# A change to a kernel

A Trainium2 kernel in raw Bass. Each change is traced through the code before it is run; then its result is given, and at the end why.

## The inputs

From the reference program:

~~~python
D_MODEL = 1024
BATCH = 1
SEQ = 1024
DEPTH = 1
GRID_W = 64
CTX_LEN = 256
EPS = 1e-6
ROPE_THETA = 10000.0
Q_BLOCK = 128
BRANCH_WIDTH = D_MODEL // 2
N_BRANCH = 3
DA_HEADS = 4
DA_V_DIM = BRANCH_WIDTH // DA_HEADS
DA_QK_DIM = DA_V_DIM // 2
POOL_WINDOWS = (2, 4, 8, 16)
POOL_GROUPS = 4
POOL_GROUP = BRANCH_WIDTH // POOL_GROUPS
WA_HEAD_DIM = 64
WA_HEADS = BRANCH_WIDTH // WA_HEAD_DIM
WA_KV_HEADS = 2
WA_GROUP = WA_HEADS // WA_KV_HEADS
WA_WINDOW = 128
WA_BLOCK = 128
D_FF = ((8 * D_MODEL + 3 * 256 - 1) // (3 * 256)) * 256
IN_SPLITS = (
    DA_HEADS * 2 * DA_QK_DIM,
    DA_HEADS * 2 * DA_QK_DIM,
    DA_HEADS * DA_V_DIM,
    BRANCH_WIDTH,
    WA_HEADS * WA_HEAD_DIM,
    WA_KV_HEADS * WA_HEAD_DIM,
    WA_KV_HEADS * WA_HEAD_DIM,
    N_BRANCH * D_MODEL,
)
kernel_name = 'hybrid_diffattn_pool_swa_adaln_block'
_drawn_inputs = setup_inputs
def setup_inputs(seed: int = 0) -> dict:
    key = jax.random.key(seed)
    ks = jax.random.split(key, 17)
    def nrm(k, shape, s):
        return jax.random.normal(k, shape, jnp.float32) * s
    return {
        'x': nrm(ks[0], (BATCH, SEQ, D_MODEL), 1.0),
        'c': nrm(ks[1], (BATCH, D_MODEL), 1.0),
        'ctx': nrm(ks[2], (BATCH, CTX_LEN, D_MODEL), 1.0),
        'c_ctx': nrm(ks[3], (D_MODEL,), 1.0),
        'w_ada': nrm(ks[4], (DEPTH, D_MODEL, 6 * D_MODEL), 0.5 * D_MODEL ** -0.5),
        'b_ada': nrm(ks[5], (DEPTH, 6 * D_MODEL), 0.02),
        'norm_g': 1.0 + nrm(ks[6], (DEPTH, 4, D_MODEL), 0.02),
        'w_in': nrm(ks[7], (DEPTH, D_MODEL, IN_WIDTH), D_MODEL ** -0.5),
        'da_lambda': nrm(ks[8], (DEPTH, 4, DA_QK_DIM), 0.1),
        'da_subln_g': 1.0 + nrm(ks[9], (DEPTH, DA_V_DIM), 0.02),
        'pool_w': nrm(ks[10], (DEPTH, POOL_GROUPS, POOL_GROUP, POOL_GROUP), POOL_GROUP ** -0.5),
        'pool_scale': 1.0 + nrm(ks[11], (DEPTH, BRANCH_WIDTH), 0.02),
        'wa_sink': nrm(ks[12], (DEPTH, WA_HEADS), 0.5),
        'w_branch': nrm(ks[13], (DEPTH, N_BRANCH, BRANCH_WIDTH, D_MODEL), BRANCH_WIDTH ** -0.5),
        'w_out': nrm(ks[14], (DEPTH, D_MODEL, D_MODEL), D_MODEL ** -0.5),
        'w_ffn_in': nrm(ks[15], (DEPTH, D_MODEL, 2 * D_FF), D_MODEL ** -0.5),
        'w_ffn_out': nrm(ks[16], (DEPTH, D_FF, D_MODEL), D_FF ** -0.5),
    }
def setup_inputs(seed=0):
    import zlib
    import numpy as np
    out = dict(_drawn_inputs(seed))
    spreads = {}
    factors = {'norm_g': 4.145, 'da_lambda': 5.024, 'da_subln_g': 8.0, 'pool_scale': 8.0, 'wa_sink': 8.0}
    for name, (base, spread) in spreads.items():
        noise = np.random.default_rng([zlib.crc32(name.encode()), seed]).standard_normal(out[name].shape)
        drawn = base * np.exp(spread * noise) if base else spread * noise
        out[name] = jnp.asarray(drawn.astype(out[name].dtype))
    for name, factor in factors.items():
        out[name] = (out[name] * factor).astype(out[name].dtype)
    return out
~~~

## The kernel

This version passes the check below. Parts that the changes do not touch are left out, as marked.

~~~python
import math
from contextlib import ExitStack
import numpy as np
import concourse.bass as bass
from concourse import mybir
F32 = mybir.dt.float32
F32R = mybir.dt.float32r
BF16 = mybir.dt.bfloat16
ALU = mybir.AluOpType
ACT = mybir.ActivationFunctionType
AX = mybir.AxisListType
P = 128
D = 1024
# ... lines 14 to 16 left out
KC = D // P
TL = SEQ // P
TT = TOK // P
HALF = 512
NH = SEQ // HALF
GRID_W = 64
# ... lines 23 to 33 left out
D_FF = ((8 * D + 3 * 256 - 1) // (3 * 256)) * 256
# ... lines 35 to 47 left out
    def __init__(self, eng, sem, base=0):
        self.eng, self.sem, self.base, self.n = eng, sem, base, 0
# ... lines 50 to 65 left out
def overlay(nc, skip, name, shape, dtype=F32, side="left"):
# ... lines 67 to 70 left out
def mixer_in(nc, sem, block, banks, io, keep):
    h_hi, h_lo, ident, neg_lam, sub_g = (keep[n] for n in ("h_hi", "h_lo", "ident", "neg_lam", "sub_g"))
    room = keep["room"][:]
    ADA, ADA_BUFS = 2 * KC, 8
# ... lines 75 to 77 left out
    CH = [range(0, 4), range(4, 8), range(8, 10)]
# ... lines 79 to 81 left out
    before = lambda kinds, p: sum(PAIRS[i] in kinds for i in range(p))
    assert [len(order[k]) for k in "gru"] == [12, 6, 2]
    with ExitStack() as ctx:
        sb = lambda n, s, d=F32: ctx.enter_context(nc.sbuf_tensor(n, s, d))
# ... lines 86 to 88 left out
        xt = [over(4096 * c, f"xt{c}", [P, 4, D]) for c in range(2)]
        xt.append(xt[0])
# ... lines 91 to 95 left out
        v_hi, v_lo = (over(5120 * j, n, [P, KC, 2 * VW], F32R) for j, n in enumerate(("v_hi", "v_lo")))
# ... lines 97 to 105 left out
        junk = z[:].bitcast(BF16)
        t1, u2 = keep["gate_row"][:, 0:HALF], keep["gate_row"][:, HALF:D]
# ... lines 108 to 133 left out
        shift, A = sb("shift", [P, KC, 2]), sb("A", [P, KC, 2])
        lamv, lamp = spare[:, 0:4 * HD].rearrange("p (a d) -> p a d", a=4), spare[:, 256:384].rearrange("p (a d) -> p a d", a=2)
        lamd, scale_b = spare[:, 384:388], spare[:, 392:400]
        rows = spare[0:2, 512:1024].rearrange("p (a n) -> p a n", a=2)
# ... lines 138 to 144 stand in the diff
        e_ready, silu_ready, ada_used, ab_ready = sem("in_e"), sem("in_silu"), sem("in_ada_used"), sem("in_ab")
# ... lines 146 to 152 stand in the diff
        kh_ready, kl_ready, kc_done, kc_hi, kc_lo = (sem(f"in_{n}") for n in ("kh", "kl", "kc_done", "kc_hi", "kc_lo"))
        kc_out = [sem(f"in_kc_out{j}") for j in range(2)]
        kq_done, kq_copied = sem("in_kq_done"), sem("in_kq_copied")
        t1_sum, t3_sum, t2_sum, t4_sum = (sem(f"in_{n}_sum") for n in ("t1", "t3", "t2", "t4"))
        cut_hi, cut_lo = ({n: sem(f"in_{n}_{part}") for n in ("T1", "T2", "T3", "T4")} for part in ("hi", "lo"))
        raw_in = [sem(f"pr_raw{j}") for j in range(2)]
        s_ready, w_hi_ready, w_lo_ready, acc_done = sem("pr_s"), sem("pr_w_hi"), sem("pr_w_lo"), sem("pr_acc")
# ... lines 160 to 163 left out
        keep["products"] = (acc_done, NP * PRODUCTS)
# ... lines 165 to 180 left out
            return tiles_of(p)[:1] + (tiles_of(p - 1)[1:] if p else [])
        def place(rt):
            if rt == 0:
# ... lines 184 to 189 stand in the diff
            xv = io["x"].rearrange("(t p) d -> p t d", p=P)
            cv = io["ctx"].rearrange("(t p) d -> p t d", p=P)
            for i in range(ADA):
                if i >= ADA_BUFS:
                    sp.wait_ge(ada_used, i - ADA_BUFS + 1)
                sp.dma_start(ada[i % ADA_BUFS], io["w_ada"][i // 2 + KC * (i % 2)]).then_inc(ada_in[i % ADA_BUFS], 16)
                if i == 3:
                    for dst, src in ((ident[:], io["ident"]), (ada_b[:], io["b_adaT"]), (norm_g[:], io["norm_gT"]),
# ... lines 198 to 213 stand in the diff
                  .then_inc(v_out[t % 2], 16)
            def load_k(j):
                src = io["w_kw"] if j == 4 else io["w_pairs"][j, 1]
# ... lines 217 to 256 left out
            for p in range(NP):
# ... lines 258 to 267 left out
                if p in LATE:
                    done = 4 * LATE.index(p)
# ... lines 270 to 296 left out
        def _(pe):
            def transposes(u):
                c, k = UN[u]
                pe.wait_ge(xn_ready, CH[c][-1] + 1)
                if u >= 2:
                    pe.wait_ge(full_ready, u - 1)
                for j in range(len(CH[c])):
                    mm = pe.transpose(banks[4 + u % 2][:, j * P:(j + 1) * P], xt[c][:, j, k * P:(k + 1) * P], ident[:])
                mm.then_inc(turned, 1)
            def turn_rows(k):
                pe.wait_ge(row_ready, k + 1)
# ... lines 308 to 314 stand in the diff
                    pe.wait_ge(ab_ready, 2 * (k - 3))
                for i in (2 * k, 2 * k + 1):
                    if i in BETWEEN:
                        transposes(BETWEEN[i])
# ... lines 319 to 321 left out
                                       start=(kk == 0), stop=(kk == KC - 1))
                    mm.then_inc(ada_used, 1)
                if k == 1:
# ... lines 325 to 332 stand in the diff
                                  [(v_hi[:, k, n * VW:(n + 1) * VW], v_lo[:, k, n * VW:(n + 1) * VW])
                                   for n in range(2)], k == 0, k == KC - 1)
                if k == KC - 1:
# ... lines 336 to 367 left out
            for n in (1, 0):
                pe.wait_ge(kc_lo, 3 - n)
                tok = slice(n * HALF, (n + 1) * HALF)
# ... lines 371 to 376 left out
            for p in range(NP):
                for i in range(PRODUCTS):
# ... lines 379 to 394 left out
                    mm.then_inc(acc_done, 1)
        def source(p, i):
            left, right = raw[p % 2]
            return (left[:, 0:KH], right[:, 0:KH], s3[:], left[:, KH:KC], left[:, 0:KH], left[:, KH:KC], right[:, KH:KC])[i]
# ... lines 399 to 414 stand in the diff
                c, k = UN[u]
                w, i = len(CH[c]) * P, c // 2
                act.wait_ge(turned, u + 1)
                if c == 0:
                    act.wait_ge(ab_ready, 2 * k + 2)
                if u == 8:
                    act.wait_ge(ada_used, ADA)
# ... lines 422 to 449 left out
                act.wait_ge(cut_lo["T4"], KH)
                act.activation(xr[0][:, n * HALF:(n + 1) * HALF], banks[6 - n], ACT.Copy).then_inc(kq_copied, 1)
            act.wait_ge(cond_in, 16)
# ... lines 453 to 472 stand in the diff
            values(2)
            for u in range(10, 16):
                modulate(u)
# ... lines 476 to 492 left out
            def weight_hi(p, i):
# ... lines 494 to 497 left out
                if p:
                    act.wait_ge(acc_done, (p - 1) * PRODUCTS + i + 1)
# ... lines 500 to 532 left out
            def first_product(p):
                act.wait_ge(acc_done, p * PRODUCTS + 1)
# ... lines 535 to 540 left out
            def second_product(p):
                act.wait_ge(acc_done, p * PRODUCTS + 2)
# ... lines 543 to 545 left out
            def upper_left(p):
                act.wait_ge(acc_done, p * PRODUCTS + 4)
# ... lines 548 to 562 left out
            def late_products(p):
                if p not in LATE:
                    return
                n = LATE.index(p)
# ... lines 567 to 603 left out
        def low_part(eng, u):
            c, k = UN[u]
            w, t0 = len(CH[c]) * P, CH[c][0] * P
# ... lines 607 to 615 left out
        def _(pool):
# ... lines 617 to 619 left out
            def rope_cos(rt, s):
# ... lines 621 to 629 left out
                pool.tensor_tensor(rot, xr[s], cos, ALU.mult).then_inc(rot_ready, 1)
# ... lines 631 to 662 left out
        def _(v):
            ch = Chain(v, dve)
            def copy_rows(k):
                v.wait_ge(ada_used, 2 * k + 2)
# ... lines 667 to 669 left out
            def modulation(k):
                v.wait_ge(row_turned, k + 1)
                ps = row_bank(k)[:, 2 * P:2 * P + 4]
# ... lines 673 to 682 stand in the diff
                    v.tensor_scalar(xt[c][:, t - a, :], xt[c][:, t - a, :], rs[:, t:t + 1], None, ALU.mult).then_inc(xn_ready, 1)
            def unit(u):
                c, k = UN[u]
                w, t0 = len(CH[c]) * P, CH[c][0] * P
# ... lines 687 to 701 left out
            v.tensor_tensor(silu[:].rearrange("p k c -> p c k"), cond[:], econd[:], ALU.mult).then_inc(silu_ready, 1)
            ch.did(v.tensor_tensor(keep["silu_x"][:], cond[:, 0, :], econd[:, 0, :], ALU.mult))
            v.wait_ge(small_in, 80)
            ch.did(v.tensor_scalar(scale_b, ada_b[:, KC:2 * KC], 1.0, None, ALU.add))
            for i in range(2):
                ins = v.tensor_tensor_reduce(out=lamp[:, i, :], in0=lamv[:, 2 * i, :], in1=lamv[:, 2 * i + 1, :],
                                             scale=1.0, scalar=0.0, op0=ALU.mult, op1=ALU.add,
                                             accum_out=lamd[:, i:i + 1])
            ins.then_inc(lam_dots, 1)
            v.wait_ge(lam_exp, 1)
            ch.did(v.scalar_tensor_tensor(out=neg_lam[:], in0=lamd[:, 3:4], scalar=-LAM_INIT, in1=lamd[:, 2:3],
                                          op0=ALU.add, op1=ALU.subtract))
            ch.link(v.tensor_scalar(sub_g[:], sub_g[:], 1.0 - LAM_INIT, None, ALU.mult))
            def v_weight_lo(k):
                v.wait_ge(vh_ready[k % 2], k // 2 + 1)
                v.tensor_tensor(v_lo[:, k, :], v_raw[:, k, :], v_hi[:, k, :].bitcast(F32), ALU.subtract).then_inc(vl_ready, 1)
            copy_rows(0)
# ... lines 719 to 725 stand in the diff
            copy_rows(6)
            modulation(5)
            unit(1)
# ... lines 729 to 731 left out
            modulation(6)
            v_weight_lo(1)
            modulation(7)
# ... lines 735 to 743 stand in the diff
            k_weight_lo(1)
            for u in range(16, len(UN)):
                unit(u)
            def s13(p):
                left, right = raw[p % 2]
# ... lines 749 to 751 left out
                v.tensor_tensor(s3[:], left[:, 0:KH], right[:, 0:KH], ALU.subtract).then_inc(s_ready, 1)
                v.wait_ge(s_ready, p * 4 + 1)
                v.tensor_tensor(right[:, 0:KH], right[:, 0:KH], right[:, KH:KC], ALU.add).then_inc(s_ready, 1)
            def s2(p):
                left, right = raw[p % 2]
                v.wait_ge(w_lo_ready, p * PRODUCTS + 1)
                v.wait_ge(s_ready, p * 4 + 2)
                v.tensor_tensor(left[:, 0:KH], right[:, 0:KH], left[:, 0:KH], ALU.subtract).then_inc(s_ready, 1)
            def s4(p):
                left, right = raw[p % 2]
                v.wait_ge(w_lo_ready, p * PRODUCTS + 4)
                v.wait_ge(s_ready, p * 4 + 3)
                v.tensor_tensor(left[:, KH:KC], left[:, KH:KC], left[:, 0:KH], ALU.subtract).then_inc(s_ready, 1)
# ... lines 765 to 786 left out
            def read_early(p):
                v.wait_ge(acc_done, p * PRODUCTS + 3)
                v.wait_ge(p5_ready, p + 1)
                v.tensor_tensor(z[:], z[:], banks[4 * (p % 2) + 3], ALU.add).then_inc(z_ready, 1)
            def shared(p):
                v.wait_ge(acc_done, p * PRODUCTS + 5)
# ... lines 793 to 797 left out
            def target(p, row, half):
                if PAIRS[p] == "r":
                    v.wait_ge(rope_out[row], 32 * (before("r", p) + 1 - row))
                    return xr[row][:, half * HALF:(half + 1) * HALF]
                v.wait_ge(ost_out[row], 16 * before("gu", p))
# ... lines 803 to 805 left out
                return ost[:, 2 * row + half, :]
# ... lines 807 to 810 left out
            def upper_right(p):
                v.wait_ge(acc_done, p * PRODUCTS + 6)
                v.tensor_tensor(target(p, 0, 1), u2, banks[4 * (p % 2) + 2], ALU.add).then_inc(c12, 1)
            def lower_left(p):
                v.wait_ge(acc_done, p * PRODUCTS + 7)
# ... lines 816 to 827 left out
            def rope_sin():
                ch.settle()
                ch.did(v.tensor_tensor(sw, sw, sin, ALU.mult))
# ... lines 831 to 837 left out
            def late_sums(p, j, between=lambda: None):
# ... lines 839 to 842 left out
                n = 4 * LATE.index(p) + j
# ... lines 844 to 848 left out
                if j:
                    for a, out in enumerate(outs):
                        v.wait_ge(late_in[j + a], 32 + 17 * (n // 4 + 1))
                        v.tensor_reduce(out, late_w[j + a][:].rearrange("p k n -> p n k"), AX.X, ALU.add).then_inc(late_used, 1)
                    return
                for k in range(KC):
                    if k == 2:
                        between()
                    for a, out in enumerate(outs):
# ... lines 858 to 908 left out
    for part, a in ((0, 0), (1, HD)):
# ... lines 910 to 923 left out
    for dst, a, part in ((k_st, 0, 0), (k_st, HD, 1), (k_sw, 0, 1), (k_sw, HD, 0)):
# ... lines 925 to 927 left out
        for part, a in ((0, 0), (1, HD)):
            src = io["qk"][8 + 2 * kv + n, part].rearrange("(s d) n -> d s n", d=HD)
            sp.dma_start(qs[n][a:a + HD, :, 0:SEQ].bitcast(F32), src[:, :, 0:SEQ]).then_inc(landed, 16)
def diff(nc, sem, block, banks, io, keep):
    psum, ident, neg_lam, o, ss = keep["psum"], keep["ident"], keep["neg_lam"], keep["o"], keep["o_ss"]
# ... lines 933 to 935 left out
    with ExitStack() as ctx:
        sb = lambda n, s, d=F32: ctx.enter_context(nc.sbuf_tensor(n, s, d))
# ... lines 938 to 946 left out
        junk = sb("junk_d", [P, P])
# ... lines 948 to 964 left out
        a_ready, av_done, o_ready, sq_done, dve = sem("da_a"), sem("da_av"), sem("da_o"), sem("da_sq"), sem("da_dve")
# ... lines 966 to 978 left out
        def _(sp):
# ... lines 980 to 1014 left out
            for j in range(2):
                sp.dma_start(keep["stage"][j][:], io["late"][:, j * D:(j + 1) * D]).then_inc(stage_in, 16)
# ... lines 1017 to 1118 left out
        def _(act):
            def exp(i, s):
# ... lines 1121 to 1124 left out
                act.activation(e[i % 2][s][:], psum[:, 3 * s * HALF:3 * s * HALF + TOK], ACT.Exp, scale=SCALE,
                               bias=neg_m[:, i % 2, s:s + 1], accum_out=sums[:, i % 2, s:s + 1]).then_inc(exp_done[s], 1)
# ... lines 1127 to 1152 left out
            def square(t):
                act.wait_ge(o_ready, t + 1)
                act.wait_ge(sq_done, t + 1)
                act.activation(junk[:], o[:, t:t + 1, :].rearrange("p a n -> p (a n)"), ACT.Square,
                               accum_out=ss[:, t:t + 1]).then_inc(sq_done, 1)
            act.sem_inc(sq_done, 1)
# ... lines 1159 to 1181 left out
        def _(v):
            def maximum(ch, i, s):
                v.wait_ge(sc_done[s], i + 1)
                ch.link(v.tensor_reduce(mx[:, s:s + 1], psum[:, 3 * s * HALF:3 * s * HALF + TOK], AX.X, ALU.max))
                v.tensor_scalar(neg_m[:, i % 2, s:s + 1], mx[:, s:s + 1], -SCALE, None, ALU.mult).then_inc(neg_ready[s], 1)
# ... lines 1187 to 1192 left out
            def combine(t):
# ... lines 1194 to 1196 left out
                v.scalar_tensor_tensor(out=a[t % 2][:], in0=e[t % 2][1][:], scalar=c1[:, t % 2:t % 2 + 1],
                                       in1=e[t % 2][0][:], op0=ALU.mult, op1=ALU.add).then_inc(a_ready, 1)
# ... lines 1199 to 1204 left out
            for i in range(STEPS):
# ... lines 1206 to 1212 left out
                if i == TILES:
                    v.wait_ge(const_in, 48)
                    v.tensor_scalar(const["nsink"][:], const["sink"][:], -1.0, None, ALU.mult).then_inc(const_ready, 1)
def load_window_keys(io, sp, kv, dst, w, first, landed):
    k = io["qk"][12]
    for tile, a, part in ((dst[0], 0, 0), (dst[0], HD, 1), (dst[1], 0, 1), (dst[1], HD, 0)):
        sp.dma_start(tile[a:a + HD].bitcast(F32), k[part, kv * HD:(kv + 1) * HD, first:first + w]).then_inc(landed, 16)
def window(nc, sem, block, banks, io, keep):
    psum, ident, y_hi, y_lo = keep["psum"], keep["ident"], keep["y_hi"], keep["y_lo"]
    o_da, ss, sub_g = keep["o"], keep["o_ss"], keep["sub_g"]
# ... lines 1223 to 1230 left out
    with ExitStack() as ctx:
        sb = lambda n, s, d=F32: ctx.enter_context(nc.sbuf_tensor(n, s, d))
# ... lines 1233 to 1248 left out
        one, (bias_t, norm_t, m2) = sb("one", [P, 1]), keep["cond_small"]
        small_in = keep["cond_in"]
# ... lines 1251 to 1260 left out
        ss_ready, root_ready, rms_ready, on_ready, ya_hi_ready = (
            sem(f"wa_{n}") for n in ("ss", "root", "rms", "on", "ya_hi"))
# ... lines 1263 to 1295 left out
        def slot(what, u, part=0):
# ... lines 1297 to 1307 left out
        def _(sp):
# ... lines 1309 to 1317 left out
            for i in range(2):
                sp.dma_start(row_in_sb[2 * i], io["b_ada"][0:1, (2 + 3 * i) * D:(3 + 3 * i) * D].to_broadcast([P, D])).then_inc(rows_in, 16)
                sp.dma_start(row_in_sb[2 * i + 1], io["norm_g"][1 + 2 * i:2 + 2 * i, :].to_broadcast([P, D])).then_inc(rows_in, 16)
# ... lines 1321 to 1471 left out
        def _(act):
            def exp(u, s):
# ... lines 1474 to 1479 left out
                act.activation(e[u % 2][s][:, 0:keys], psum[:, 2 * s * HALF + CTX:2 * s * HALF + CTX + keys], ACT.Exp, scale=SCALE,
                               bias=neg_m[:, u % 2, s:s + 1], accum_out=sums[:, u % 2, s:s + 1]).then_inc(exp_done[s], 1)
# ... lines 1482 to 1520 left out
            for i in range(STEPS):
# ... lines 1522 to 1541 left out
                if i == 3:
                    act.wait_ge(ss_ready, 1)
                    act.activation(ss[:], ss[:], ACT.Sqrt).then_inc(root_ready, 1)
# ... lines 1545 to 1552 left out
        def _(pool):
# ... lines 1554 to 1567 left out
            for g in range(GROUPS):
                if g >= 2:
                    pool.wait_ge(ya_hi_ready, g - 1)
                nc.gpsimd.tensor_tensor(on[g % 2][:], o_da[:, 4 * g:4 * g + 4, :],
                                        ss[:, 4 * g:4 * g + 4].unsqueeze(2).to_broadcast([P, 4, P]), ALU.mult).then_inc(on_ready, 1)
# ... lines 1573 to 1575 left out
        def _(v):
# ... lines 1577 to 1595 left out
            def output(u):
# ... lines 1597 to 1601 left out
                v.tensor_tensor(o[u % 2][:], banks[4 + b][:, 0:P].rearrange("p (s d) -> p s d", s=2),
                                rec[:, u % 4, :].unsqueeze(2).to_broadcast([P, 2, HD]), ALU.mult).then_inc(o_ready, 1)
# ... lines 1604 to 1618 left out
            def da_lo(g):
                b, used = slot("da", g)
                v.wait_ge(ya_hi_ready, g + 1)
                v.scalar_tensor_tensor(out=y_part(y_lo, 0, g), in0=banks[4 + b], scalar=sub_g[:, 0:1],
                                       in1=y_part(y_hi, 0, g).bitcast(F32), op0=ALU.mult, op1=ALU.subtract).then_inc(free[b], 1)
            def pool_lo(g):
                b, used = slot("pool", g)
                v.wait_ge(pooled_ready, g + 1)
                v.scalar_tensor_tensor(out=y_part(y_lo, 1, g), in0=banks[4 + b], scalar=pscale[:, g // NH:g // NH + 1],
                                       in1=y_part(y_hi, 1, g).bitcast(F32), op0=ALU.mult, op1=ALU.subtract).then_inc(free[b], 1)
# ... lines 1629 to 1631 left out
            v.memset(one[:], 1.0).then_inc(one_ready, 1)
            v.wait_ge(const_ready, 3)
            for i in range(STEPS):
                if i - 1 in COND_STEPS:
                    n = COND_STEPS.index(i - 1)
                    b, used = slot("cond", n)
                    v.wait_ge(small_in, 32)
# ... lines 1639 to 1642 left out
                if i - 1 == COND_STEPS[-1]:
                    v.tensor_copy(B2[:], m2[:, 0:KC]).then_inc(cond_done, 1)
                    v.scalar_tensor_tensor(out=A2[:], in0=m2[:, KC:2 * KC], scalar=1.0, in1=norm_t[:, 2, :], op0=ALU.add,
                                           op1=ALU.mult).then_inc(cond_done, 1)
# ... lines 1647 to 1650 left out
                if i == 3:
                    v.wait_ge(*att["squares"])
                    v.tensor_scalar(ss[:], ss[:], 1.0 / DA_V, EPS, ALU.mult, ALU.add).then_inc(ss_ready, 1)
# ... lines 1654 to 1662 left out
                if i == 3:
                    v.wait_ge(root_ready, 1)
                    v.reciprocal(ss[:], ss[:]).then_inc(rms_ready, 1)
# ... lines 1666 to 1698 left out
def merge(nc, sem, block, banks, io, keep):
    y_hi, y_lo, m = keep["y_hi"], keep["y_lo"], keep["m"]
    psum, first, done = keep["psum"], keep["merge_first"], keep["branches"]
    with ExitStack() as ctx:
        sb = lambda n, s, d=F32: ctx.enter_context(nc.sbuf_tensor(n, s, d))
# ... lines 1704 to 1709 left out
        acc_done = first["acc"]
# ... lines 1711 to 1732 left out
        def _(pe):
            first["product"](pe, 2)
            for t in range(1, KC):
                pe.wait_ge(w_lo_ready, t)
                for a, i in enumerate(order(t)):
# ... lines 1738 to 1749 left out
                    mm.then_inc(acc_done, 1)
        @block.scalar
        def _(act):
            act.wait_ge(*done["rows"])
            for t in range(1, KC):
                act.wait_ge(w_in[t % 2], 16 * (t // 2 + 1))
                if t >= 3:
                    act.wait_ge(acc_done, 3 * (t - 1))
# ... lines 1758 to 1767 left out
        def _(v):
            ch = Chain(v, dve)
            for t in range(KC):
                out = m[:, t, :]
                v.wait_ge(g_in[t % 2], 16 * (t // 2 + 1))
                for a, i in enumerate(order(t)):
                    n = 3 * t + a
                    r = n % 4
                    v.wait_ge(acc_done, n + 1)
# ... lines 1777 to 1785 left out
def residual_ffn_in(nc, sem, block, banks, io, keep):
    psum, ident, m, h2, b1_hi, b1_lo = (keep[n] for n in ("psum", "ident", "m", "h2", "b1_hi", "b1_lo"))
    A2, B2, row = keep["A2"], keep["B2"], keep["gate_row"]
# ... lines 1789 to 1792 left out
    with ExitStack() as ctx:
        sb = lambda n, s, d=F32: ctx.enter_context(nc.sbuf_tensor(n, s, d))
        w_in = keep["o_in"] + [sem(f"rs_w_in{j}") for j in range(2, 6)]
        before, passed, m_first = keep["merge"], sem("rs_passed"), sem("rs_m_first")
# ... lines 1797 to 1799 left out
        with ExitStack() as first:
            fb = lambda n, s, d=F32: first.enter_context(nc.sbuf_tensor(n, s, d))
            w_hi, w_lo = fb("o_hi", [P, KC, D], F32R), fb("o_lo", [P, KC, D], F32R)
            x = [fb(f"o_x{j}", [P, D]) for j in range(2)]
            junk, xn = fb("o_junk", [P, D], BF16), fb("o_xn", [P, D])
            ss, rs = fb("o_ss", [P, 2, 2]), fb("o_rs", [P, 2, 2])
        m_hi, m_lo = keep["cut_hi"], keep["cut_lo"]
        w_raw = [w[:] for w in stage] + [keep["o_raw"][:, j, :] for j in range(4)]
        x_in, x_out = ([sem(f"rs_{n}{j}") for j in range(2)] for n in ("x_in", "x_out"))
        w_hi_ready, w_lo_ready, m_hi_ready, m_lo_ready = (sem(f"rs_{n}") for n in ("w_hi", "w_lo", "m_hi", "m_lo"))
        acc_done, ss_ready, mean_ready, root_ready, taken = (sem(f"rs_{n}") for n in ("acc", "ss", "mean", "root", "taken"))
# ... lines 1811 to 1870 left out
        def _(sp):
# ... lines 1872 to 1879 left out
            for t in range(2):
                sp.dma_start(x[t][:], io["x"][t * P:(t + 1) * P, :]).then_inc(x_in[t], 16)
# ... lines 1882 to 1884 left out
            for t in range(TL):
                if t >= 2:
                    sp.wait_ge(x_out[t % 2], 16 * (t // 2))
                    sp.wait_ge(xn_ready, t - 1)
                    sp.dma_start(x[t % 2][:], io["x"][t * P:(t + 1) * P, :]).then_inc(x_in[t % 2], 16)
# ... lines 1890 to 1932 left out
        def _(pe):
# ... lines 1934 to 1953 left out
            for t in range(TL):
# ... lines 1955 to 1973 left out
                mm.then_inc(acc_done, 1)
# ... lines 1975 to 2021 left out
        def _(act):
            def cut_m(t):
                if t >= 2:
                    act.wait_ge(acc_done, t - 1)
                act.activation(m_hi[t % 2][:], m[:, :, t * P:(t + 1) * P], ACT.Copy).then_inc(m_hi_ready, 1)
            def square(t):
                act.wait_ge(acc_done, t + 1)
                if t:
                    act.wait_ge(ss_ready, 2 * t)
                act.activation(junk[:], psum[:, 2 * (t % 2) * HALF:2 * (t % 2 + 1) * HALF], ACT.Square,
                               accum_out=ss[:, t % 2, 0:1]).then_inc(ss_ready, 1)
                act.wait_ge(mean_ready, 2 * t + 1)
                act.activation(rs[:, t % 2, 0:1], ss[:, t % 2, 0:1], ACT.Sqrt).then_inc(root_ready, 1)
            def square_x(t):
                act.wait_ge(x_ready, t + 1)
                act.wait_ge(ss_ready, 2 * t + 1)
                act.activation(junk[:], x[t % 2][:], ACT.Square, accum_out=ss[:, t % 2, 1:2]).then_inc(ss_ready, 1)
                act.wait_ge(mean_ready, 2 * t + 2)
                act.activation(rs[:, t % 2, 1:2], ss[:, t % 2, 1:2], ACT.Sqrt).then_inc(root_ready, 1)
# ... lines 2041 to 2045 left out
            def cut_ff():
                act.wait_ge(acc_done, LAST)
# ... lines 2048 to 2251 left out
        def _(v):
# ... lines 2253 to 2306 left out
            for t in range(TL):
                acc = psum[:, 2 * (t % 2) * HALF:2 * (t % 2 + 1) * HALF]
                root = lambda i: rs[:, t % 2, i:i + 1]
                v.wait_ge(ss_ready, 2 * t + 1)
                v.tensor_scalar(ss[:, t % 2, 0:1], ss[:, t % 2, 0:1], 1.0 / D, EPS, ALU.mult, ALU.add).then_inc(mean_ready, 1)
# ... lines 2312 to 2317 left out
                v.wait_ge(x_in[t % 2], 16 * (t // 2 + 1))
# ... lines 2319 to 2322 left out
                v.tensor_scalar(ss[:, t % 2, 1:2], ss[:, t % 2, 1:2], 1.0 / D, EPS, ALU.mult, ALU.add).then_inc(mean_ready, 1)
# ... lines 2324 to 2326 left out
                v.tensor_scalar(xn[:], x[t % 2][:], root(1), None, ALU.mult).then_inc(xn_ready, 1)
# ... lines 2328 to 2391 left out
            def finish(p, q, ch):
# ... lines 2393 to 2407 left out
                for n, part in enumerate((o[:, 0, :], z[:])):
                    v.wait_ge(silu_ready, p * 2 + n + 1)
                    v.tensor_tensor(o[:, n, :], g[n][:], part, ALU.mult).then_inc(f_ready, 1)
# ... lines 2411 to 2475 left out
def ffn_out_buffers(nc, sem, io, keep):
    SLOT, FIRST = 4 * HALF, KH
    T = TL // 2
    b = {"slots": [overlay(nc, SLOT * j, f"u_slot{j}", [P, 4, HALF], F32R, "right") for j in range(4)]}
    with ExitStack() as ctx:
        sb = lambda n, s, d=F32: ctx.enter_context(nc.sbuf_tensor(n, s, d))
        first = sb("u_first", [P, KC, SEQ])
        b["slots"] += [sb(f"u_slot{j}", [P, 4, HALF], F32R) for j in range(4, RING)]
        b["x"] = [sb(f"u_x{t}", [P, D]) for t in range(T)]
        b["row"] = sb("late_row", [P, D])
        b["high"], b["low"] = sb("u_high", [P, T, D]), sb("u_low", [P, T, D])
        rest, other = sb("u_chain", [P, PRODUCT_STEPS - FIRST, HALF]), sb("u_other", [P, PRODUCT_STEPS, HALF])
        seconds = [sb(f"u_second{n}", [P, HALF])[:] for n in range(SECONDS)]
        b["junk"], b["ss"] = sb("u_junk", [P, D], BF16), sb("u_ss", [P, 12])
# ... lines 2490 to 2518 left out
    def sp_load(sp, s):
# ... lines 2520 to 2527 left out
        for first_step, stored in keep["f_stored"]:
            if s == first_step:
                sp.wait_ge(*stored)
# ... lines 2531 to 2557 left out
    def dve_sum(v, s):
# ... lines 2559 to 2569 left out
        out, left, right = {P1: (chain[j], second, main), P5: (chain[j], main, chain[j]),
                            P3: (other[:, j, :], main, second), P2: (chain[j], main, chain[j])}[i]
        v.tensor_tensor(out, left, right, ALU.subtract).then_inc(b["w_sum_sem"], 1)
    keep["ffn_out"], keep["ffn_out_cuts"] = b, {"sp": sp_load, "act": act_cut, "f": f_cut, "dve": dve_cut, "sum": dve_sum, "second": sp_second}
def ffn_out(nc, sem, block, banks, io, keep):
    T, AHEAD = TL // 2, 4
    end_of = lambda i: (i + 1) * PRODUCT_STEPS - 1
    b, cuts, before = keep["ffn_out"], keep["ffn_out_cuts"], keep["ffn"]
    low, high, x, row, junk, ss = (b[n] for n in ("low", "high", "x", "row", "junk", "ss"))
    acc_k, acc_done = b["acc_k_sem"], b["acc_sem"]
    x_in, row_in = [sem(f"fo_x_in{t}") for t in range(T)], sem("fo_row_in")
    copied, joined = sem("fo_copied"), sem("fo_joined")
    sq_high, weighed, rest_ready = sem("fo_sq_high"), sem("fo_weighed"), sem("fo_rest")
    ss_ready, mean_ready, root_ready, y_ready, out_ready, stored, dve = (
        sem(f"fo_{n}") for n in ("ss", "mean", "root", "y", "out", "stored", "dve"))
# ... lines 2585 to 2590 stand in the diff
        for s in range(SECONDS):
            cuts["second"](sp, s)
        for s in range(6, STEPS):
            cuts["second"](sp, s - SUM_LAG)
# ... lines 2595 to 2597 left out
            if s == 3 * PRODUCT_STEPS:
                for t in range(T):
                    sp.dma_start(x[t][:], io["x_mid"][t]).then_inc(x_in[t], 16)
                sp.dma_start(row[:], io["late_row"].to_broadcast([P, D])).then_inc(row_in, 16)
        for t in range(T):
# ... lines 2603 to 2612 stand in the diff
        ONTO = (P6, P3, P7, P4)
        READ = {P6: (copied, T), P3: (copied, 2 * T), P7: (copied, 3 * T)}
        def tile(i, s, t):
            slot = b["slots"][s % RING]
            at = slice(t * P, (t + 1) * P)
# ... lines 2618 to 2635 left out
        for s in range(STEPS - AHEAD):
            i = s // PRODUCT_STEPS
            ready(s)
            for t in range(T):
# ... lines 2640 to 2642 left out
                if s == end_of(i):
                    mm.then_inc(acc_done, 1)
# ... lines 2645 to 2648 left out
        for t in range(T):
            for s in range(STEPS - AHEAD, STEPS):
                mm = tile(P4, s, t)
            mm.then_inc(acc_done, 1)
    @block.scalar
    def _(act):
        def copies(i, bank, rows, part):
            act.wait_ge(acc_done, T * (i + 1))
            for t in range(T):
                act.activation(part(rows, t), bank[t], ACT.Copy).then_inc(copied, 1)
        def squares(n, rows, ready, count, done):
            for t in range(T):
# ... lines 2661 to 2663 left out
                act.activation(junk[:, 0:n], rows(t), ACT.Square, accum_out=ss[:, (8 if n < D else 0) + t:(9 if n < D else 1) + t])\
                   .then_inc(done, 1)
        for s in range(2, STEPS):
# ... lines 2667 to 2669 left out
            if s == end_of(P1) + RING:
                copies(P1, X, low, left)
            if s == end_of(P5) + RING:
                copies(P5, Y, high, right)
            if s == end_of(P6) + RING:
                copies(P6, X, low, right)
            if s == end_of(P2) + RING + 1:
                squares(D, lambda t: low[:, t, :], joined, T, ss_ready)
            if s == end_of(P2) + RING + 3:
                act.wait_ge(mean_ready, 1)
                act.activation(ss[:, 0:T], ss[:, 0:T], ACT.Sqrt).then_inc(root_ready, 1)
            if s == end_of(P7) + RING:
                squares(HALF, lambda t: right(high, t), joined, 2 * T, sq_high)
        act.wait_ge(sq_high, T)
        for t in range(T):
            n = T + t
            act.wait_ge(acc_done, 6 * T + t + 1)
            act.wait_ge(ss_ready, n)
            act.activation(junk[:, 0:HALF], X[t], ACT.Square, accum_out=ss[:, n:n + 1]).then_inc(ss_ready, 1)
            act.wait_ge(mean_ready, t + 2)
            act.activation(ss[:, n:n + 1], ss[:, n:n + 1], ACT.Sqrt).then_inc(root_ready, 1)
    @block.vector
    def _(v):
        ch = Chain(v, dve)
        def join(i, bank, rows, part):
            v.wait_ge(copied, 3 * T)
            for t in range(T):
                v.wait_ge(acc_done, T * i + t + 1)
                v.tensor_tensor(part(rows, t), bank[t], part(rows, t), ALU.add).then_inc(joined, 1)
        def lower(t):
            v.scalar_tensor_tensor(out=low[:, t, :], in0=low[:, t, :], scalar=ss[:, t:t + 1], in1=row[:], op0=ALU.mult, op1=ALU.mult)\
             .then_inc(y_ready, 1)
        def lower_out(t):
            v.wait_ge(y_ready, t + 1)
            v.wait_ge(x_in[t], 16)
# ... lines 2705 to 2708 left out
        for s in range(2, STEPS):
# ... lines 2710 to 2716 left out
            if s == end_of(P2) + RING:
                join(P2, Y, low, left)
            if s == end_of(P2) + RING + 2:
                v.wait_ge(ss_ready, T)
                v.tensor_scalar(ss[:, 0:T], ss[:, 0:T], 1.0 / D, EPS, ALU.mult, ALU.add).then_inc(mean_ready, 1)
            if s == end_of(P2) + RING + 4:
                v.wait_ge(row_in, 16)
                v.wait_ge(root_ready, 1)
                ch.link(v.reciprocal(ss[:, 0:T], ss[:, 0:T]))
# ... lines 2726 to 2728 left out
            if s == end_of(P7) + RING - 1:
                join(P7, X, high, right)
            if s == end_of(P7) + RING + 2:
                v.wait_ge(sq_high, T)
                v.tensor_scalar(ss[:, 8:12], ss[:, 8:12], 1.0 / D, EPS, ALU.mult, ALU.add).then_inc(rest_ready, 1)
        for t in range(T):
            v.tensor_tensor(right(high, t), right(high, t), row[:, HALF:D], ALU.mult).then_inc(weighed, 1)
        v.wait_ge(rest_ready, 1)
# ... lines 2737 to 2751 stand in the diff
    row = np.repeat(np.arange(rows, dtype=f), GRID_W)
    col = np.tile(np.arange(GRID_W, dtype=f), rows)
    n_freq = HD // 4
    inv = (f(ROPE_THETA) ** (-np.arange(n_freq, dtype=f) / f(n_freq))).astype(f)
    ang = np.concatenate([row[:, None] * inv, col[:, None] * inv], axis=-1).astype(f)
# ... lines 2757 to 2793 left out
SCRATCH = {"qk": [13, 2, P, TOK], "u": [BC, P, SEQ], "late": [P, 2 * D], "vals": [DA_HEADS + 1, TT, P, P],
           "gates": [3, KC, P, SEQ], "f": [FC, P, SEQ], "fs": [FC // 2, P, 4, HALF], "x_mid": [TL, P, D], "late_row": [1, D]}
def program(nc, io, upto=99):
    with ExitStack() as ctx:
        lasting = lambda name: ctx.enter_context(nc.semaphore(name))
        taken = []
        def sem(name):
            taken.append(nc.alloc_semaphore(name=name))
            return taken[-1]
        tensor = lambda stack, n, s, d=F32, side="left": stack.enter_context(nc.sbuf_tensor(n, s, d, side=side))
        psum = ctx.enter_context(nc.psum_tensor("psum", [P, 8 * HALF], F32))
        banks = [psum[:, i * HALF:(i + 1) * HALF] for i in range(8)]
        keep = {"psum": psum, "silu_x": tensor(ctx, "silu_x", [P, KC]), "ident": tensor(ctx, "ident", [P, P]),
                "neg_lam": tensor(ctx, "neg_lam", [P, 1]), "sub_g": tensor(ctx, "sub_g_sb", [P, 1]),
                "gate_row": tensor(ctx, "gate_row", [P, D]),
# ... lines 2809 to 2823 left out
        both = ctx.enter_context(ExitStack())
# ... lines 2825 to 2833 left out
        keep["stage"] = [tensor(ctx, f"stage{j}", [P, D]) for j in range(2)]
        keep["late_rows"] = tensor(attention, "late_rows", [P, 2 * D], F32, "right")
# ... lines 2836 to 2845 left out
        keep["o_raw"] = overlay(nc, 2 * BC * SEQ + 2 * 3 * BC * P, "o_raw", [P, 4, D])
# ... lines 2847 to 2853 left out
        if True:
            keep["b_raw"] = [tensor(ys, f"b_raw{j}", [P, 3, BC, P]) for j in range(2)]
            for j, part in enumerate(("hi", "lo")):
                if j == 0:
                    keep["rows"] = overlay(nc, 0, "rows", [P, 4, D])
                    keep["early"] = overlay(nc, 4 * D, "early", [P, 2 * D])
# ... lines 2860 to 2902 left out
~~~

## The check

Each version is built for the chip and then run in the instruction-level simulator with its race detector on. The run must end, and the outputs must be finite and agree with the reference within bounds. A version can fail by a data race, a semaphore race, a deadlock, NaN or inf, wrong values, a read of memory that it has not written, or a refusal by the build. The simulator fills memory that was never written with NaN and refuses most reads of bytes that still belong to an earlier tile. The race detector takes semaphore waits and drains, with what follows from them, as order. Queue order serves between TensorE's matmuls and transposes, except in the row-tile case below; on another engine it does not order a compute instruction's write after an earlier compute instruction's read, whatever the distance. It also counts as data races, when nothing orders them, two engines on one PSUM bank and 32-partition quadrant, reads included; two matmuls from different row tiles of one tiling mode into one bank and quadrant; and two Pool instructions in which different Q7 cores both read or both write the same 16 partitions, the cores being counted from each operand's start partition. A wait on an engine's compute instruction covers its earlier compute instructions. Most reads of SBUF or PSUM bytes last written under another tensor's name are refused, padding included.

## Change 1, to the kernel above

~~~diff
--- before.py
+++ after.py
@@ -138,7 +138,7 @@
         row_bank = lambda k: banks[(6, 7, 2, 3)[k % 4]]
         row_ready, row_turned = sem("in_rows"), sem("in_rows_turned")
         ss, rs = sb("ss", [P, TT]), sb("rs", [P, TT])
-        small_in, x_in = sem("in_small"), {c: sem(f"in_x{c}") for c in (1, 2)}
+        small_in, ctx_in, x1_in = sem("in_small"), sem("in_ctx"), [sem(f"in_x1_{j}") for j in range(4)]
         cond_in = sem("in_cond")
         x0_in = wv_in = late_in = [sem(f"in_x0_wv_late{t}") for t in range(4)]
         ada_in = kw_in = [sem(f"in_ada_kw{j}") for j in range(ADA_BUFS)]
@@ -146,7 +146,7 @@
         sq_done, mean_ready, rs_ready, xn_ready = sem("in_sq"), sem("in_mean"), sem("in_rs"), sem("in_xn")
         turned, full_ready, hi_ready, dve = sem("in_turned"), sem("in_full"), sem("in_hi"), sem("in_dve")
         lo_ready = [sem(f"in_lo{j}") for j in range(2)]
-        lam_dots, lam_exp = sem("in_lam_dots"), sem("in_lam_exp")
+        lam_dots, lam_exp, table_ready = sem("in_lam_dots"), sem("in_lam_exp"), sem("in_root_table")
         vh_ready = [sem(f"in_vh{j}") for j in range(2)]
         vl_ready, v_done, v_copied = sem("in_vl"), sem("in_v_done"), sem("in_v_copied")
         v_out = [sem(f"in_v_out{j}") for j in range(2)]
@@ -184,6 +184,7 @@
                 return 12
             n, j = divmod(rt - 1, 2)
             return n + 4 * j if n < 4 else 8 + 2 * (n - 4) + j
+        TOKENS_BEHIND = (7, 8, 9, 11)
         @block.sync
         def _(sp):
             sp.dma_start(cond[:], io["cT"]).then_inc(cond_in, 16)
@@ -198,16 +199,17 @@
                                      (sub_g[:], io["sub_g"])):
                         sp.dma_start(dst, src).then_inc(small_in, 16)
                     sp.dma_start(spare[:, 0:4 * HD], io["da_lambda"].to_broadcast([P, 4 * HD])).then_inc(small_in, 16)
-                if i in (7, 8, 9, 10):
-                    t = i - 7
+                if i in TOKENS_BEHIND:
+                    t = TOKENS_BEHIND.index(i)
                     sp.dma_start(xt[0][:, t, :], xv[:, t, :]).then_inc(x0_in[t], 16)
             for j in range(4):
                 sp.wait_ge(x0_in[j], 16)
                 sp.dma_start(v_raw[:, 2 * j:2 * j + 2, :], io["w_v"][:, 2 * j:2 * j + 2, :]).then_inc(wv_in[j], 16)
-            sp.wait_ge(ada_used, ADA)
-            sp.dma_start(xt[1][:], xv[:, 4:8, :]).then_inc(x_in[1], 16)
+            for j in range(4):
+                sp.wait_ge(ada_used, ADA - 3 + j)
+                sp.dma_start(xt[1][:, j, :], xv[:, 4 + j, :]).then_inc(x1_in[j], 16)
             sp.wait_ge(turned, 8)
-            sp.dma_start(xt[2][:, 0:2, :], cv).then_inc(x_in[2], 16)
+            sp.dma_start(xt[2][:, 0:2, :], cv).then_inc(ctx_in, 16)
             def store_v(t):
                 sp.wait_ge(v_copied, 2 * t + 2)
                 sp.dma_start(io["vals"][:, t].rearrange("g p n -> p g n"), v_st[t % 2].rearrange("p (g n) -> p g n", n=P))\
@@ -308,7 +310,7 @@
                 for j in range(2):
                     mm = pe.transpose(row_bank(k)[:, 2 * P + 2 * j:2 * P + 2 * j + 2], rows[:, k % 2, j * P:(j + 1) * P], ident[0:2, 0:2])
                 mm.then_inc(row_turned, 1)
-            BETWEEN = {13: 0, 14: 1, 15: 2}
+            BETWEEN = {14: 0, 15: 1}
             pe.wait_ge(silu_ready, 1)
             for k in range(KC):
                 if k >= 4:
@@ -325,8 +327,9 @@
                     pe.wait_ge(small_in, 80)
                 if k:
                     turn_rows(k - 1)
+            transposes(2)
+            turn_rows(KC - 1)
             transposes(3)
-            turn_rows(KC - 1)
             def value(t, k):
                 tok = slice(t * P, (t + 1) * P)
                 mm = wide_product(pe, [banks[2 * (t % 2) + n][:, 0:VW] for n in range(2)], (h_hi[:, k, tok], h_lo[:, k, tok]),
@@ -399,16 +402,15 @@
         SUMS = {1: 2, 2: 1, 4: 3, 5: 4}
         @block.scalar
         def _(act):
-            def statistics(c):
+            def square(t):
+                c = t // 4
+                j = t - CH[c][0]
+                act.wait_ge(*((x0_in[j], 16), (x1_in[j], 16), (ctx_in, 16))[c])
+                if t:
+                    act.wait_ge(sq_done, t)
+                act.activation(junk, xt[c][:, j, :], ACT.Square, accum_out=ss[:, t:t + 1]).then_inc(sq_done, 1)
+            def root(c):
                 a, b = CH[c][0], CH[c][-1] + 1
-                if c:
-                    act.wait_ge(x_in[c], 16)
-                for t in CH[c]:
-                    if c == 0:
-                        act.wait_ge(x0_in[t], 16)
-                    if t:
-                        act.wait_ge(sq_done, t)
-                    act.activation(junk, xt[c][:, t - a, :], ACT.Square, accum_out=ss[:, t:t + 1]).then_inc(sq_done, 1)
                 act.wait_ge(mean_ready, c + 1)
                 act.activation(rs[:, a:b], ss[:, a:b], ACT.Sqrt).then_inc(rs_ready, 1)
             def modulate(u):
@@ -453,20 +455,31 @@
             act.activation(econd[:], cond[:], ACT.Exp, scale=-1.0).then_inc(e_ready, 1)
             act.wait_ge(lam_dots, 1)
             act.activation(lamd[:, 2:4], lamd[:, 0:2], ACT.Exp).then_inc(lam_exp, 1)
+            act.wait_ge(lam_exp, 1)
+            act.activation(rs[:, 0:2], lamd[:, 2:4], ACT.Sqrt).then_inc(table_ready, 1)
+            act.wait_ge(table_ready, 1)
             def v_weight_hi(k):
                 act.wait_ge(wv_in[k // 2], 32)
                 act.activation(v_hi[:, k, :], v_raw[:, k, :], ACT.Copy).then_inc(vh_ready[0], 1)
-            statistics(0)
+            for t in CH[0]:
+                square(t)
+            root(0)
             modulate(0)
             modulate(1)
             for u in range(2, 6):
                 v_weight_hi(2 * (u - 2))
                 modulate(u)
+                if u >= 4:
+                    square(u)
             modulate(6)
+            square(6)
+            square(7)
             modulate(7)
-            statistics(1)
+            root(1)
             values(0)
-            statistics(2)
+            for t in CH[2]:
+                square(t)
+            root(2)
             values(1)
             modulate(8)
             modulate(9)
@@ -673,10 +686,12 @@
                 v.tensor_scalar(shift[:, k, :], ps[:, 0:2], ada_b[:, k:k + 1], None, ALU.add).then_inc(ab_ready, 1)
                 v.tensor_scalar(A[:, k, :], ps[:, 2:4], scale_b[:, k:k + 1], norm_g[:, 0, k:k + 1], ALU.add, ALU.mult)\
                  .then_inc(ab_ready, 1)
-            def statistics(c):
+            def mean(c):
                 a, b = CH[c][0], CH[c][-1] + 1
                 v.wait_ge(sq_done, b)
                 v.tensor_scalar(ss[:, a:b], ss[:, a:b], 1.0 / D, EPS, ALU.mult, ALU.add).then_inc(mean_ready, 1)
+            def normalise(c):
+                a, b = CH[c][0], CH[c][-1] + 1
                 v.wait_ge(rs_ready, c + 1)
                 ch.link(v.reciprocal(rs[:, a:b], rs[:, a:b]))
                 for t in CH[c]:
@@ -719,7 +734,8 @@
             for k in range(4):
                 copy_rows(k + 1)
                 modulation(k)
-            statistics(0)
+            mean(0)
+            normalise(0)
             copy_rows(5)
             modulation(4)
             unit(0)
@@ -735,9 +751,11 @@
             for k in range(3, KC):
                 unit(k)
                 v_weight_lo(k - 1)
+            mean(1)
             v_weight_lo(7)
-            statistics(1)
-            statistics(2)
+            normalise(1)
+            mean(2)
+            normalise(2)
             for u in range(8, 16):
                 unit(u)
             k_weight_lo(0)
@@ -2585,6 +2603,7 @@
     X, Y = banks[0:T], banks[T:2 * T]
     left, right = (lambda rows, t: rows[:, t, 0:HALF]), (lambda rows, t: rows[:, t, HALF:D])
     row_of = lambda n: io["out"][n * P:(n + 1) * P, :]
+    LAST_PARTS = (slice(HALF, D), slice(0, HALF))
     @block.sync
     def _(sp):
         sp.wait_ge(*before["products"])
@@ -2603,10 +2622,13 @@
             sp.wait_ge(out_ready, t + 1)
             sp.dma_start(row_of(t), low[:, t, :]).then_inc(stored, 16)
             sp.dma_start(x[t][:], io["x_mid"][T + t]).then_inc(x_in[t], 16)
-        for t in range(T):
+        for t in range(T - 1):
             sp.wait_ge(y_ready, T + t + 1)
             sp.dma_start(row_of(T + t), high[:, t, :]).then_inc(stored, 16)
-        sp.wait_ge(stored, 16 * 2 * T)
+        for n, part in enumerate(LAST_PARTS):
+            sp.wait_ge(y_ready, 2 * T + n)
+            sp.dma_start(row_of(2 * T - 1)[:, part], high[:, T - 1, part]).then_inc(stored, 16)
+        sp.wait_ge(stored, 16 * (2 * T + 1))
     @block.tensor
     def _(pe):
         BANKS = {P1: X, P5: Y, P6: X, P3: Y, P2: Y, P7: X, P4: X}
@@ -2737,15 +2759,17 @@
         for t in range(T):
             n = T + t
             one = ss[:, n:n + 1]
+            v.wait_ge(acc_done, 6 * T + t + 1)
+            v.tensor_tensor(left(high, t), X[t], row[:, 0:HALF], ALU.mult).then_inc(weighed, 1)
             v.wait_ge(ss_ready, n + 1)
             v.tensor_scalar(one, one, 1.0 / D, ss[:, 8 + t:9 + t], ALU.mult, ALU.add).then_inc(mean_ready, 1)
-            v.tensor_tensor(left(high, t), X[t], row[:, 0:HALF], ALU.mult).then_inc(weighed, 1)
             v.wait_ge(root_ready, t + 2)
             ch.link(v.reciprocal(one, one))
             v.wait_ge(weighed, T + t + 1)
             v.wait_ge(x_in[t], 32)
-            v.scalar_tensor_tensor(out=high[:, t, :], in0=high[:, t, :], scalar=one, in1=x[t][:], op0=ALU.mult, op1=ALU.add)\
-             .then_inc(y_ready, 1)
+            for part in (LAST_PARTS if t == T - 1 else (slice(0, D),)):
+                v.scalar_tensor_tensor(out=high[:, t, part], in0=high[:, t, part], scalar=one, in1=x[t][:, part], op0=ALU.mult, op1=ALU.add)\
+                 .then_inc(y_ready, 1)
 def tables():
     f = np.float32
     rows = SEQ // GRID_W
~~~

### Trace

1. The diff, hunk by hunk.
   - Semaphores: `x_in` becomes `ctx_in` and `x1_in[0..3]`; `table_ready` is added.
   - SP: `xt[0]` rows issue behind i = 7, 8, 9, 11. `xt[1]` goes in four row loads, each behind `ada_used`. The ctx load signals `ctx_in`.
   - PE: `BETWEEN` becomes {14: 0, 15: 1}. `transposes(2)`, `turn_rows(7)`, `transposes(3)` follow the loop (banks 4, 5 and row banks).
   - ACT: `statistics` splits into `square(t)` and `root(c)`, some squares move between modulates, and a dummy Sqrt writes `rs[:, 0:2]`.
   - DVE: `statistics` splits into `mean(c)` and `normalise(c)`.
   - ffn_out: `LAST_PARTS` stores the last row in two halves, with new `y_ready` and `stored` counts. In the DVE tail, the read of `X[t]` moves ahead of the `ss_ready` wait.

2. New loads. The old `xt[1]` load waited `ada_used` 16. The new rows j = 0..3 wait `ada_used, ADA - 3 + j`, which is 13, 14, 15, 16.
   With 8 buffers, matmul i = 12 + j is the last user of `ada[4 + j]`. If that buffer lies under row j, the value 13 + j is exactly the needed count. The layout lines (86 to 88 and 91 to 95) are left out, so this overlap stays undecided. Each `x1_in[j]` gets one DMA of 16 and is awaited at 16; `ctx_in` likewise. No two DMAs share a new semaphore.

3. `TOKENS_BEHIND.index(i)` maps 7, 8, 9, 11 to t = 0, 1, 2, 3, so every row is still loaded once into its `x0_in[t]`. Row 3 now issues after the SP wait for i = 11 (`ada_used` 4) instead of i = 10. `ada_used` 4 comes from k = 0, 1 and needs no tokens, so there is no cycle.

4. PE order: can the new order hang?
   - `transposes(0)` at i = 14 needs `xn_ready` 4, hence `normalise(0)`, which needs `rs_ready` 1 from `root(0)`. ACT squares 0..3 need x0 loads and, ahead of them on ACT, the `lam_dots` wait, which DVE meets after `small_in` 80. DVE reaches `mean(0)` after `copy_rows(4)`, which needs `ada_used` 10, and `modulation(3)`. i = 14 comes after those.
   - At k = 7 the PE waits `ab_ready` 8, supplied by modulation 0..3.
   - `turn_rows(6)` needs `copy_rows(6)`, which stands after `unit(0)` on DVE. `unit(0)` depends on `transposes(0)`, already issued.
   - `transposes(2)` waits `full_ready` 1, and `modulate(0)` can run from `turned` 1. `turn_rows(7)` needs row 7 copied; part of that DVE stretch is left out, but the printed `unit(1)` depends only on transposes already issued.
   No cycle shows in printed lines.

5. ACT statistics. In the u loop, u = 4 runs `square(4)`, u = 5 runs `square(5)`; then 6 and 7 precede `modulate(7)`. Each `square(t)` waits `sq_done, t`, so squares run 0, 1, ..., 9 and junk writes are serial. `square(4)` needs `x1_in[0]`, behind `ada_used` 13. SP first passes its `x0_in` waits; those are plain loads. Squares 6 and 7 need `ada_used` 15 and 16, which PE gives after `transposes(1)`. The loop closes without waiting on ACT's later work.

6. DVE halves. `mean(1)` waits `sq_done` 8, after `unit(7)`; `square(7)` stands before `modulate(7)` on ACT, so it comes earlier. `root(1)` waits `mean_ready` 2, and `normalise(1)` waits `rs_ready` 2. `mean(2)` waits `sq_done` 10; ACT gets there after `values(0)`, whose v weights need `v_weight_lo(7)`, issued before `normalise(1)`. `root(2)` waits `mean_ready` 3. The counts agree.

7. Table warm-up. `act.activation(rs[:, 0:2], lamd[:, 2:4], ACT.Sqrt)` reads exponentials written by the previous ACT instruction, and `act.wait_ge(lam_exp, 1)` closes that read. DVE also reads `lamd`, which is a read against a read in SBUF. `rs[:, 0:2]` is rewritten by `root(0)` after `act.wait_ge(table_ready, 1)`. The inputs are positive exponentials.

8. Store counts, T = 4. `lower` gives `y_ready` 1..4. High rows t = 0, 1, 2 give 5, 6, 7; the last row's halves give 8 and 9. SP waits 5, 6, 7, then `2 * T + n` = 8, 9. Stores number 4 + 3 + 2 = 9, and `16 * (2 * T + 1)` is 144 = 9 × 16. `LAST_PARTS` covers columns 512..1023 and 0..511 in the same order on both engines.

9. The DVE tail. New order for t:
   `v.wait_ge(acc_done, 6 * T + t + 1)`
   `v.tensor_tensor(left(high, t), X[t], row[:, 0:HALF], ALU.mult)`
   `v.wait_ge(ss_ready, n + 1)`.
   ACT for the same t:
   `act.wait_ge(acc_done, 6 * T + t + 1)`
   `act.wait_ge(ss_ready, n)`
   `act.activation(junk[:, 0:HALF], X[t], ACT.Square, ...).then_inc(ss_ready, 1)`.
   Question: what orders the two reads of bank `X[t]`?
   t = 0: both engines pass on `acc_done` 25. ACT's `ss_ready` 4 comes from its own earlier low squares. DVE signals nothing between its read of bank 0 and ACT's Square that ACT awaits: the read increments `weighed`, which only DVE awaits. In the other direction, DVE's wait for `ss_ready` 5, which follows the Square, now stands behind the read. Neither read is ordered with the other.

10. Other trips. t = 1: after `mean_ready` 2, ACT squares `X[1]` on `acc_done` 26 and `ss_ready` 5. DVE reads `X[1]` on `acc_done` 26 too, its last ACT wait being `root_ready` 2 of t = 0. t = 3 has the same shape with `acc_done` 28 and `ss_ready` 7. All four banks are exposed, over all 128 partitions. Formerly the DVE read followed `ss_ready` n + 1, hence the completed Square.
    The Trainium skill's PSUM page says ScalarE and VectorE on one bank and quadrant collide, reads against reads included, and that the chip does not arbitrate. The check counts this pair as a race. The added `acc_done` wait orders only PE's write against DVE.

11. Rest of that hunk. `left(high, t)` is multiplied into before the split `scalar_tensor_tensor`, and `v.wait_ge(weighed, T + t + 1)` closes that read-after-write. `x_in[t]` 32 still covers the reload of `x[t]`. Operand legality is unchanged: one PSUM input, SBUF output.

12. Weighing. The mixer's reordering shows no cycle or wrong count in printed lines; the unseen overlay of ada buffers under `xt[1]` is a lesser doubt, and would also be a data race. The certain fault is the tail: VectorE and ScalarE both read bank `X[t]` after the same `acc_done` value, with nothing between them. The forecast is a data race, by PSUM bank conflict in ffn_out's last loop.

Verdict before the run: it fails with a data race (chance of passing: 4 in 100).

### Result

The version failed with a data race.

~~~text
PsumBankConflict: PSUM bank conflict (core 0): Activation READ(psum) and the earlier DVE READ(psum) both use PSUM bank 0, partitions 0-31, and nothing orders them: the earlier instruction is DVE instruction #1691 and engine Activation is only synchronized with DVE instructions through #1686.
Prior Instruction I-17191 : DVE TensorTensor wait:S[fo_acc]>=25 out=[dt.float32@u_high_set:[[4096, 128], [1, 512]]] in=[dt.float32@psum_set:[[4096, 128], [1, 512]], dt.float32@late_row_set:[[1024, 128], [1, 512]]] op=AluOpType.mult  update:S[fo_weighed]++1
Current Instruction I-16675 : ACT Activation wait:S[fo_ss]>=4 out=[dt.bfloat16@u_junk_set:[[1024, 128], [1, 512]], dt.float32@u_ss_set+4:[[12, 128], [1, 1]]] in=[dt.float32@psum_set:[[4096, 128], [1, 512]], 0, 1, 0] func=ActivationFunctionType.Square  update:S[fo_ss]++1
~~~

## Trying a fix

Step 9 found this: DVE #1691 is the t = 0 product (`fo_acc` 25), the Activation its Square (`fo_ss` 4), bank 0; step 10 adds the other trips. A repair must order each pair. Awaiting `weighed` on ACT does so while keeping the product early.

~~~diff
--- before.py
+++ after.py
@@ -2707,4 +2707,5 @@
             n = T + t
             act.wait_ge(acc_done, 6 * T + t + 1)
+            act.wait_ge(weighed, T + t + 1)
             act.wait_ge(ss_ready, n)
             act.activation(junk[:, 0:HALF], X[t], ACT.Square, accum_out=ss[:, n:n + 1]).then_inc(ss_ready, 1)
~~~

The right halves raise `weighed` to T, and product t raises it to T + t + 1, so Square t follows the DVE read of its bank. Product t needs nothing from ACT beyond trip t - 1, so no cycle arises. Later increments follow the counted ones on DVE. The remaining risk is a fault hidden behind the first, such as a wrong store count or a left-out line, and it looks small. Chance of passing: 92 in 100.

The patched version passed the check.

The pass confirms the cure: every Square of `X[t]` now follows DVE's read of that bank; the patched version was not run on a chip. The multiply keeps its early place, and what is given up is any overlap of that read with the Square. The other place to mend is DVE, with the multiply behind `v.wait_ge(ss_ready, n + 1)`. The other hunks passed together, and no run tested one alone.

## Why change 1 failed

The deciding rule is in the check and in the Trainium skill's PSUM page: two engines on one bank and quadrant need an order, even when both only read. Before the change, the wait for the Square's own increment stood ahead of the DVE multiply and gave that order.

A chip can go wrong as well, whenever the two reads overlap in time: by that page overlapping ScalarE and VectorE reads raise `PSUM_COLLISION` and mostly return wrong data, with no arbitration (not run on a chip).

The trace in hindsight. Steps 9 and 10 decided it and hold.

Step 5 is false in one count: "Squares 6 and 7 need `ada_used` 15 and 16, which PE gives after `transposes(1)`". `ada_used` 15 comes from i = 14, after `transposes(0)`; only 16, from i = 15, follows `transposes(1)`. Its conclusion stands.

Step 2 left the overlap of `ada` with `xt[1]` open because the layout lines are left out, and steps 4 and 6 lean on partly unseen mixer code. The patched version keeps those mixer hunks and passed, which settles those doubts as far as the simulator checks them.

To carry over. When a PSUM read is moved ahead of a semaphore wait, check whether that wait was also what kept it apart from another engine's access, a read included, to the same bank and quadrant. A wait on the matmul that filled the bank does not order two readers.
